# A change to a kernel

A Trainium2 kernel in Tile. Each change is traced through the code before it is run; then its result is given, and at the end why.

## The inputs

From the reference program:

~~~python
D_MODEL = 1024
BATCH = 1
SEQ = 256
DEPTH = 2
EPS = 1e-6
A_HEADS = 8
A_DHEAD = 64
A_QK = A_HEADS * 2 * A_DHEAD
A_V = A_HEADS * 2 * A_DHEAD
Q_BLOCK = 128
M_HEADS = 8
M_DQK = 64
M_DV = 128
M_QK = M_HEADS * M_DQK
M_V = M_HEADS * M_DV
CONV_K = 4
CHUNK = 64
F_BIAS_OFFSET = 3.0
D_FF = 2816
FFN_SCALE = 0.5
SPLIT_SIZES = [A_QK, A_QK, A_V, M_QK, M_QK, M_V, M_V, M_HEADS, M_HEADS, 2 * D_MODEL]
SPLIT_IDX = [int(v) for v in np.cumsum(SPLIT_SIZES)[:-1]]
C_IN = int(sum(SPLIT_SIZES))
kernel_name = "hybrid_diffattn_mlstm_macaron"
_drawn_inputs = setup_inputs
def setup_inputs(seed: int = 0) -> dict:
    key = jax.random.key(seed)
    ks = iter(jax.random.split(key, 32))
    L = DEPTH
    def nrm(shape, scale):
        return scale * jax.random.normal(next(ks), shape, jnp.float32)
    def gain(shape):
        return 1.0 + nrm(shape, 0.05)
    return {
        "x": nrm((BATCH, SEQ, D_MODEL), 1.0),
        "ffn1_norm_pre": gain((L, D_MODEL)),
        "ffn1_w_gu": nrm((L, D_MODEL, 2 * D_FF), D_MODEL ** -0.5),
        "ffn1_w_down": nrm((L, D_FF, D_MODEL), D_FF ** -0.5),
        "ffn1_norm_post": gain((L, D_MODEL)),
        "mix_norm_pre": gain((L, D_MODEL)),
        "w_in": nrm((L, D_MODEL, C_IN), D_MODEL ** -0.5),
        "attn_lam_q1": nrm((L, A_DHEAD), 0.1),
        "attn_lam_k1": nrm((L, A_DHEAD), 0.1),
        "attn_lam_q2": nrm((L, A_DHEAD), 0.1),
        "attn_lam_k2": nrm((L, A_DHEAD), 0.1),
        "attn_norm_w": gain((L, 2 * A_DHEAD)),
        "conv_w": nrm((L, CONV_K, 2 * M_QK), CONV_K ** -0.5),
        "conv_b": nrm((L, 2 * M_QK), 0.02),
        "igate_b": nrm((L, M_HEADS), 0.1),
        "fgate_b": F_BIAS_OFFSET + nrm((L, M_HEADS), 0.5),
        "mlstm_norm_w": gain((L, M_HEADS, M_DV)),
        "w_proj_a": nrm((L, A_V, D_MODEL), A_V ** -0.5),
        "w_proj_m": nrm((L, M_V, D_MODEL), M_V ** -0.5),
        "gate_b": nrm((L, 2 * D_MODEL), 0.01),
        "w_out": nrm((L, D_MODEL, D_MODEL), D_MODEL ** -0.5),
        "mix_norm_post": gain((L, D_MODEL)),
        "ffn2_norm_pre": gain((L, D_MODEL)),
        "ffn2_w_gu": nrm((L, D_MODEL, 2 * D_FF), D_MODEL ** -0.5),
        "ffn2_w_down": nrm((L, D_FF, D_MODEL), D_FF ** -0.5),
        "ffn2_norm_post": gain((L, D_MODEL)),
    }
def setup_inputs(seed=0):
    import zlib
    import numpy as np
    out = dict(_drawn_inputs(seed))
    spreads = {}
    factors = {'attn_lam_q2': 3.45, 'conv_b': 3.218, 'igate_b': 64.0, 'gate_b': 8.0}
    for name, (base, spread) in spreads.items():
        noise = np.random.default_rng([zlib.crc32(name.encode()), seed]).standard_normal(out[name].shape)
        drawn = base * np.exp(spread * noise) if base else spread * noise
        out[name] = __import__('jax').numpy.asarray(drawn.astype(out[name].dtype))
    for name, factor in factors.items():
        out[name] = (out[name] * factor).astype(out[name].dtype)
    return out
~~~

## The kernel

This version passes the check below. Parts that the changes do not touch are left out, as marked.

~~~python
import heapq
import math
from contextlib import ExitStack
import concourse.bass as bass
import concourse.tile as tile
from concourse import mybir
from concourse.masks import make_identity
from concourse._compat import with_exitstack
F32 = mybir.dt.float32
F32R = mybir.dt.float32r
BF16 = mybir.dt.bfloat16
AF = mybir.ActivationFunctionType
ALU = mybir.AluOpType
AX = mybir.AxisListType
P = 128
D = 1024
KD = D // P
T = 2
FF = 2816
FC = 256
NCH = FF // FC
H = 8
EPS = 1e-6
NEG = -1e30
AHEAD = 4
RAW_BUFS = 5
W_BUFS = 8
MM_NS = 216
TR_NS = 107
ATT_STEP0 = 7000
ATT_STEP1 = 5000
REC_STEP = 3500
COLS = 49
class WeightStream:
    def __init__(self, nc, raw, hi, lo):
        self.nc, self.raw, self.hi, self.lo = nc, raw, hi, lo
        self.specs, self.index, self.done, self.next = [], {}, {}, 0
    def add(self, key, src, dims):
        self.index[key] = len(self.specs)
        self.specs.append((src, dims))
    def _emit(self, i):
# ... lines 42 to 47 left out
        raw = self.raw.tile([P, D], F32, tag="raw", name=f"raw{i}")
# ... lines 49 to 51 left out
        hi = self.hi.tile([P, D], F32R, tag="whi", name=f"whi{i}")
        lo = self.lo.tile([P, D], F32R, tag="wlo", name=f"wlo{i}")
# ... lines 54 to 56 left out
    def load_to(self, n):
        while self.next < min(n, len(self.specs)):
            self._emit(self.next)
            self.next += 1
    def get(self, key):
        i = self.index[key]
        self.load_to(i + AHEAD + 1)
        return self.done[i]
class Flow:
    def __init__(self):
        self.now, self.heap, self.count = 0, [], 0
    def spawn(self, gen, wait):
        task = [False]
        self._push(wait, gen, task)
        return task
    def _push(self, wait, gen, task):
        heapq.heappush(self.heap, (self.now + wait, self.count, gen, task))
        self.count += 1
    def step(self):
        ready, _, gen, task = heapq.heappop(self.heap)
        self.now = max(self.now, ready)
        try:
            cost, wait = next(gen)
        except StopIteration:
            task[0] = True
            return
        self.now += cost
        self._push(wait, gen, task)
    def ran(self, n):
        self.now += MM_NS * n
        while self.heap and self.heap[0][0] <= self.now:
            self.step()
    def need(self, *tasks):
        while not all(t[0] for t in tasks):
            self.step()
@with_exitstack
def kernel_body(ctx: ExitStack, tc: tile.TileContext, I, out):
    nc = tc.nc
    x_in = I["x"]
    L = I["w_in"].shape[0]
    ctx.enter_context(tc.manual_schedule(engines={mybir.EngineType.PE}))
    flow = Flow()
    const = ctx.enter_context(tc.tile_pool(name="const", bufs=1))
    big = ctx.enter_context(tc.tile_pool(name="big", bufs=13))
    xtp = ctx.enter_context(tc.tile_pool(name="xtp", bufs=1))
    raw_pool = ctx.enter_context(tc.tile_pool(name="raw", bufs=RAW_BUFS))
    hi_pool = ctx.enter_context(tc.tile_pool(name="whi", bufs=W_BUFS))
    lo_pool = ctx.enter_context(tc.tile_pool(name="wlo", bufs=W_BUFS))
    w4 = ctx.enter_context(tc.tile_pool(name="w4", bufs=5))
    wb = ctx.enter_context(tc.tile_pool(name="wb", bufs=2))
    w2 = ctx.enter_context(tc.tile_pool(name="w2", bufs=4))
    w1 = ctx.enter_context(tc.tile_pool(name="w1", bufs=6))
    sm = ctx.enter_context(tc.tile_pool(name="sm", bufs=3))
    acc = ctx.enter_context(tc.tile_pool(name="acc", bufs=2, space=bass.MemoryType.PSUM))
    mm = ctx.enter_context(tc.tile_pool(name="mm", bufs=2, space=bass.MemoryType.PSUM))
    tr = ctx.enter_context(tc.tile_pool(name="tr", bufs=2, space=bass.MemoryType.PSUM))
    def bt(nm, dt=F32, n=D):
        return big.tile([P, n], dt, tag="big", name=nm)
    W = WeightStream(nc, raw_pool, hi_pool, lo_pool)
    def add_ffn(l, n):
        gu, dn = I[f"ffn{n}_w_gu"][l], I[f"ffn{n}_w_down"][l]
        guv = gu.rearrange("(k p) (g f) -> p k g f", p=P, g=2)
        for c in range(NCH):
            for kp in range(KD // 2):
                src = [(guv[:, 2 * kp + j, :, c * FC:(c + 1) * FC], (j,)) for j in range(2)]
                W.add((l, n, "gu", c, kp), src, (2, 2, FC))
            for k in range(2 * c - 2, 2 * c if c < NCH - 1 else 2 * NCH):
                if k >= 0:
                    W.add((l, n, "dn", k), [(dn[k * P:(k + 1) * P, :], ())], (D,))
    C0 = dict(q=0, k=1024, v=2048, mq=3072, mk=3584, mv=4096, mo=5120, gate=6144, gl=6160)
    CHUNKS = [("q", 0), ("k", 0), ("va", 0), ("vg", 0), ("q", 1), ("k", 1), ("v", 1), ("mq", 0), ("mk", 0),
              ("mv", 0), ("mv", 1), ("mo", 0), ("mo", 1)]
    GLC = [("gl", 0), ("gl", 1), ("gl", 2), ("gl", 3)]
    SHAPES = {"va": (4, 256), "vg": (3, 272)}
    def add_chunk(l, c):
        w = I["w_in"][l].rearrange("(k p) c -> p k c", p=P)
        nk, n = SHAPES.get(c[0], (2, 512))
        for k in range(0, KD, nk):
            kk = min(nk, KD - k)
            ks = slice(k, k + kk)
            if c[0] == "vg":
                src = [(w[:, ks, 2304:2560], (slice(None), slice(0, 256))),
                       (w[:, ks, 6144:6160], (slice(None), slice(256, 272)))]
            else:
# ... lines 141 to 143 left out
    def add_proj(l, n):
        for k in range(KD):
            W.add((l, n, k), [(I[n][l, k * P:(k + 1) * P, :], ())], (D,))
# ... lines 147 to 156 left out
    x = const.tile([P, T, D], F32, name="x")
    first_row = const.tile([KD, P], F32, name="first_row")
    for hh in range(2):
# ... lines 160 to 166 left out
    ident = const.tile([P, P], F32, name="ident")
    make_identity(nc, ident)
    nhalf = const.tile([P, 16], F32, name="nhalf")
    nc.gpsimd.memset(nhalf, -0.5)
    qmask = const.tile([P, P], F32, name="qmask")
# ... lines 172 to 174 left out
    smask = const.tile([P, P], F32, name="smask")
# ... lines 176 to 178 left out
    econst = const.tile([P, 16], F32, name="econst")
    nc.gpsimd.memset(econst, math.e)
    ones_h = const.tile([H, 256], F32, name="ones_h")
    nc.gpsimd.memset(ones_h, 1.0)
    cols = const.tile([P, L * COLS], F32, name="cols")
    lamn = const.tile([P, L], F32, name="lamn")
    gbias = const.tile([P, L, 2 * H], F32, name="gbias")
    def small_operands():
        rows = sm.tile([L * COLS, P], F32, tag="rows", name="rows", bufs=1)
        lamv = w2.tile([P, L, 4, 64], F32, tag="w2", name="lamv")
# ... lines 189 to 199 left out
        pc = tr.tile([P, 512], F32, tag="tr", name="pcols")
        nc.tensor.transpose(out=pc[:, :L * COLS], in_=rows, identity=ident[:L * COLS, :L * COLS])
        nc.vector.tensor_copy(cols, pc[:, :L * COLS])
        for l in range(L):
# ... lines 204 to 206 left out
            dots = sm.tile([P, 2], F32, tag="dots", name=f"dots{l}", bufs=2)
            prod = w1.tile([P, 2, 64], F32, tag="w1", name=f"prod{l}")
# ... lines 209 to 211 left out
            ex = sm.tile([P, 2], F32, tag="dots", name=f"lamexp{l}", bufs=2)
# ... lines 213 to 216 left out
    def row(ap, nm):
        b = wb.tile([P, D], F32, tag="wb", name=nm)
        nc.sync.dma_start(out=b, in_=ap.partition_broadcast(P))
        return b
    def split_out(dst_h, dst_l, src):
        nc.scalar.copy(dst_h, src)
        nc.vector.tensor_tensor(dst_l, src, dst_h.bitcast(F32), op=ALU.subtract)
    def scaled_split_out(dst_h, dst_l, src, w):
        nc.scalar.activation(dst_h, src, AF.Copy, scale=w)
        nc.vector.scalar_tensor_tensor(dst_l, src, w, dst_h.bitcast(F32), op0=ALU.mult, op1=ALU.subtract)
    def new_xT(t, nm):
        return tuple(xtp.tile([P, KD, P], F32R, tag=f"xT{p}{t}", name=f"{nm}{p}{t}") for p in "hl")
    def transposes(src, g, nm):
        pt = tr.tile([P, 4, P], F32, tag="tr", name=f"{nm}p{g}")
        for j in range(4):
            k = 4 * g + j
            nc.tensor.transpose(out=pt[:, j, :], in_=src[:, k * P:(k + 1) * P], identity=ident)
        return pt
    def transposed(src, xT, nm):
        for g in range(2):
            pt = transposes(src, g, nm)
            split_out(xT[0][:, 4 * g:4 * g + 4, :], xT[1][:, 4 * g:4 * g + 4, :], pt)
            yield 4 * TR_NS, 300
    def squares(src, scale, nm, halves):
        ss = sm.tile([P, 2], F32, tag="ss", name=f"{nm}_ss")
        for hh in halves:
            junk = w2.tile([P, 512], BF16, tag="junk", name=f"{nm}_j{hh}", bufs=2)
            nc.scalar.activation(junk, src[:, 512 * hh:512 * hh + 512], AF.Square, scale=scale,
                                 accum_out=ss[:, hh:hh + 1])
        return ss
    def rsqrt(dst, ss, eps, nm):
        v = sm.tile([P, 1], F32, tag="rv", name=f"{nm}_v")
        nc.gpsimd.tensor_scalar(v, ss[:, 0:1], ss[:, 1:2], eps, op0=ALU.add, op1=ALU.add)
        nc.gpsimd.tensor_tensor(dst, v, nhalf[:, 0:1], op=ALU.pow)
    def inverse_rms(t, rt, nm):
        ss = squares(x[:, t, :], 1.0 / 32.0, nm, range(2))
        rsqrt(rt[:, t:t + 1], ss, EPS, nm)
    class Sublayer:
        def __init__(self, i, post, pre):
            self.post_row, self.pre_row = post, pre
            self.nm = f"s{i + 1}"
        def begin(self):
            self.post = self.pre = None
            if self.pre_row is not None:
                self.rt = sm.tile([P, T], F32, tag="rt", name=f"{self.nm}rt", bufs=2)
                self.xT, self.tasks = [None] * T, [None] * T
        def load(self):
            self.post = row(self.post_row, f"{self.nm}post")
            if self.pre_row is not None:
                self.pre = row(self.pre_row, f"{self.nm}pre")
        def prepare(self, t):
            if self.pre is not None:
                self.xp = w4.tile([P, D], F32, tag="w4", name=f"{self.nm}xp{t}")
                for hh in range(2):
                    s = slice(512 * hh, 512 * hh + 512)
                    nc.vector.tensor_tensor(self.xp[:, s], x[:, t, s], self.pre[:, s], op=ALU.mult)
            self.yw = w4.tile([P, D], F32, tag="w4", name=f"{self.nm}yw{t}")
            self.xw = w4.tile([P, D], F32, tag="w4", name=f"{self.nm}xw{t}") if self.pre is not None else None
            self.ss = sm.tile([P, 2], F32, tag="ss", name=f"{self.nm}ss{t}")
        def half(self, t, y, hh, scale):
            s = slice(512 * hh, 512 * hh + 512)
            junk = w2.tile([P, 512], BF16, tag="junk", name=f"{self.nm}_j{t}{hh}", bufs=2)
            nc.scalar.activation(junk, y[:, s], AF.Square, scale=scale, accum_out=self.ss[:, hh:hh + 1])
            nc.vector.tensor_tensor(self.yw[:, s], y[:, s], self.post[:, s], op=ALU.mult)
            if self.pre is not None:
                nc.vector.tensor_tensor(self.xw[:, s], self.yw[:, s], self.pre[:, s], op=ALU.mult)
        def finish(self, t):
            r = sm.tile([P, 1], F32, tag="rr", name=f"{self.nm}r{t}")
            rsqrt(r, self.ss, 4.0 * EPS, f"{self.nm}y{t}")
            hs = [slice(512 * hh, 512 * hh + 512) for hh in range(2)]
            if self.pre is not None:
                for s in hs:
                    nc.vector.scalar_tensor_tensor(self.xw[:, s], self.xw[:, s], r, self.xp[:, s],
                                                   op0=ALU.mult, op1=ALU.add)
                self.xT[t] = new_xT(t, f"{self.nm}xT")
                self.tasks[t] = flow.spawn(transposed(self.xw, self.xT[t], f"{self.nm}xT{t}"), 2200)
            for s in hs:
                nc.vector.scalar_tensor_tensor(x[:, t, s], self.yw[:, s], r, x[:, t, s], op0=ALU.mult, op1=ALU.add)
                if self.pre is None:
                    nc.sync.dma_start(out=out[0, t * P:(t + 1) * P, s], in_=x[:, t, s])
            if self.pre is not None:
                inverse_rms(t, self.rt, f"{self.nm}n{t}")
    def mm3(ps, s, w, first, last):
        sh, sl = s
        wh, wl = w
        nc.tensor.matmul(ps, lhsT=sh, rhs=wh, start=first, stop=False)
        nc.tensor.matmul(ps, lhsT=sh, rhs=wl, start=False, stop=False)
        nc.tensor.matmul(ps, lhsT=sl, rhs=wh, start=False, stop=last)
        flow.ran(3)
    def dense(y, s, w, first, last, halves=(0, 1)):
        for hh in halves:
            c = slice(512 * hh, 512 * hh + 512)
            mm3(y[:, c], s, (w[0][:, c], w[1][:, c]), first, last)
    def dense_tail(ys, n, ks, operand, weights, prepare, half, finish):
        for t in range(T):
            prepare(t)
            for hh in range(2):
                for k in ks:
                    dense(ys[t], operand(t, k), weights(k), k == 0, k == n - 1, (hh,))
                half(t, ys[t], hh)
            finish(t)
    def ffn(l, n, sub_in, so):
        ys = [acc.tile([P, D], F32, tag="acc", name=f"y{l}{n}_{t}") for t in range(T)]
        hT = {}
        tasks = {}
        def hidden(c, t, hh):
            pt = tr.tile([P, 2, P], F32, tag="tr", name=f"hp{l}{n}_{c}_{t}")
            for j in range(2):
                nc.tensor.transpose(out=pt[:, j, :], in_=hh[:, j * P:(j + 1) * P], identity=ident)
            split_out(hT[c][0][:, t], hT[c][1][:, t], pt)
            yield 2 * TR_NS, 0
        def gu(c):
            for t in range(T):
                if c == 0:
                    flow.need(sub_in.tasks[t])
                xh, xl = sub_in.xT[t]
                rt = sub_in.rt[:, t:t + 1]
                ps = mm.tile([P, 512], F32, tag="mm", name=f"gu{l}{n}_{c}_{t}")
                for k in range(KD):
                    w = [p[:, k % 2].rearrange("p g f -> p (g f)") for p in W.get((l, n, "gu", c, k // 2))]
                    mm3(ps, (xh[:, k, :], xl[:, k, :]), w, k == 0, k == KD - 1)
                if t == 0:
                    hT[c] = [big.tile([P, T, 2, P], F32R, tag="big", name=f"hT{p}{l}{n}_{c}") for p in "hl"]
                sg = w1.tile([P, FC], F32, tag="w1", name=f"sg{l}{n}_{c}_{t}")
                nc.scalar.activation(sg, ps[:, 0:FC], AF.Silu, scale=rt)
                hh = w1.tile([P, FC], F32, tag="w1", name=f"hh{l}{n}_{c}_{t}")
                nc.vector.scalar_tensor_tensor(hh, ps[:, FC:], rt, sg, op0=ALU.mult, op1=ALU.mult)
                tasks[c, t] = flow.spawn(hidden(c, t, hh), 1700)
        def operand(t, k):
            c, j = divmod(k, 2)
            flow.need(tasks[c, t])
            return hT[c][0][:, t, j, :], hT[c][1][:, t, j, :]
        def weights(k):
            return W.get((l, n, "dn", k))
        for c in range(NCH):
            gu(c)
            if 1 <= c < NCH - 1:
                for k in (2 * c - 2, 2 * c - 1):
                    for t in range(T):
                        dense(ys[t], operand(t, k), weights(k), k == 0, False)
            if c == 0:
                so.load()
        dense_tail(ys, 2 * NCH, range(2 * NCH - 4, 2 * NCH), operand, weights, so.prepare,
                   lambda t, y, hh: so.half(t, y, hh, 1.0 / 16.0), so.finish)
    def mix(l, sub_in, so):
        cb = l * COLS
        rt = sub_in.rt
        rq = sm.tile([P, T], F32, tag="rq", name=f"rq{l}", bufs=2)
        rh = sm.tile([P, T], F32, tag="rh", name=f"rh{l}", bufs=2)
        def chunk(c, handle):
            nk, n = SHAPES.get(c[0], (2, 512))
            for t in range(T):
                if c == CHUNKS[0]:
                    flow.need(sub_in.tasks[t])
                    nc.vector.tensor_scalar_mul(rq[:, t:t + 1], rt[:, t:t + 1], 0.125)
                    nc.vector.tensor_scalar_mul(rh[:, t:t + 1], rt[:, t:t + 1], 0.5)
                xh, xl = sub_in.xT[t]
                ps = mm.tile([P, 512], F32, tag="mm", name=f"in{l}_{c[0]}{c[1]}_{t}")
                for k in range(KD):
                    w = [p[:, k % nk] for p in W.get((l, "in", c, k // nk))]
                    mm3(ps[:, :n], (xh[:, k, :], xl[:, k, :]), w, k == 0, k == KD - 1)
                handle(t, ps)
        def proj(n, sT, tasks):
            ys = [acc.tile([P, D], F32, tag="acc", name=f"{n}{l}_{t}") for t in range(T)]
            def operand(t, k):
                flow.need(*tasks[t])
                return sT(t, k)
            def weights(k):
                return W.get((l, n, k))
            for t in range(T):
                for k in range(KD // 2):
                    dense(ys[t], operand(t, k), weights(k), k == 0, False)
            return ys, KD, range(KD // 2, KD), operand, weights
        qT, kT, v, qk, mv, hm, mo, sel = ({} for _ in range(8))
        yaT, ymT = {}, {}
        joins = {}
        tasks = {}
        def to_T(dst, scale, g, nm):
            dst[g] = bt(f"{nm}T{l}_{g}").rearrange("p (h q) -> p h q", h=4)
            def turn(t, s):
                pt = tr.tile([P, 4, P], F32, tag="tr", name=f"{nm}p{l}_{g}_{t}")
                for j in range(4):
                    nc.tensor.transpose(out=pt[:, j, :], in_=s[:, j * P:(j + 1) * P], identity=ident)
                nc.vector.tensor_copy(dst[g][:, :, t * P:(t + 1) * P], pt)
                yield 4 * TR_NS, 600
            def handle(t, ps):
                s = w2.tile([P, 512], F32, tag="w2", name=f"{nm}{l}_{g}_{t}")
                nc.scalar.activation(s, ps, AF.Copy, scale=scale[:, t:t + 1])
                tasks[nm, g, t] = flow.spawn(turn(t, s), 1200)
            return handle
        gsb = sm.tile([P, T, 2 * H], F32, tag="gsb", name=f"gsb{l}", bufs=1)
        nMh = sm.tile([H, 384], F32R, tag="nMh", name=f"nMh{l}", bufs=1)
        nMl = sm.tile([H, 384], F32R, tag="nMl", name=f"nMl{l}", bufs=1)
        gtok = sm.tile([P, T, H], F32, tag="gtok", name=f"gtok{l}", bufs=1)
        em = sm.tile([P, T, H], F32, tag="em", name=f"em{l}", bufs=1)
        def gates():
            def s16(nm):
                return sm.tile([P, T, H], F32, tag="s16", name=f"{nm}{l}", bufs=8)
# ... lines 415 to 430 left out
            gp = tr.tile([P, 512], F32, tag="tr", name=f"gp{l}")
# ... lines 432 to 434 left out
            gT = w2.tile([H, 512], F32, tag="w2", name=f"gT{l}")
            F, g, M, m = (w1.tile([H, 256], F32, tag="w1", name=f"{n}{l}") for n in ("Fc", "gg", "Mx", "mt"))
# ... lines 437 to 445 left out
            sel[0] = sm.tile([H, H], F32R, tag="sel", name=f"sel{l}", bufs=1)
            nc.vector.tensor_copy(sel[0], ident[0:H, 0:H])
            yield 4 * TR_NS, 6000
            gp2 = tr.tile([P, 512], F32, tag="tr", name=f"gp2{l}")
# ... lines 450 to 457 left out
            yield 4 * TR_NS, 1000
        def v0(half):
            def handle(t, ps):
                dst = v[0][:, t, 2 * half:2 * half + 2, :].rearrange("p h d -> p (h d)")
                nc.scalar.activation(dst, ps[:, 0:256], AF.Copy, scale=rt[:, t:t + 1])
                if half:
                    nc.vector.scalar_tensor_tensor(gsb[:, t, :], ps[:, 256:272], rt[:, t:t + 1], gbias[:, l, :],
                                                   op0=ALU.mult, op1=ALU.add)
            return handle
        def v1(t, ps):
            nc.scalar.activation(v[1][:, t].rearrange("p h d -> p (h d)"), ps, AF.Copy, scale=rt[:, t:t + 1])
        def group_norm(src, g, mul, eps, nm):
            sq = w4.tile([P, T, 4, P], F32, tag="w4", name=f"{nm}sq{l}_{g}")
            nc.scalar.activation(sq, src, AF.Square)
            ss = sm.tile([P, 8], F32, tag="ss8", name=f"{nm}ss{l}_{g}")
            nc.vector.reduce_sum(ss, sq.rearrange("p t h v -> p (t h) v"), axis=AX.X)
            nc.vector.tensor_scalar(ss, ss, mul, eps, op0=ALU.mult, op1=ALU.add)
            r = sm.tile([P, 8], F32, tag="rr8", name=f"{nm}r{l}_{g}")
            nc.gpsimd.tensor_tensor(r, ss, nhalf[:, :8], op=ALU.pow)
            nc.vector.tensor_tensor(src, src, r.rearrange("p (t h) -> p t h", t=T).unsqueeze(3).broadcast_to([P, T, 4, P]),
                                    op=ALU.mult)
        def join(key, n, then, wait):
            joins[key] = joins.get(key, 0) + 1
            if joins[key] == n:
                tasks[key] = flow.spawn(then, wait)
        def attend(h, o):
            g, hh = divmod(h, 4)
            nm = f"{l}_{h}"
            q, k, va = qT[g], kT[g], v[g]
            S = acc.tile([P, 2, 512], F32, tag="acc", name=f"S{nm}")
            for mp in range(2):
                r = slice(64 * mp, 64 * mp + 64)
                nc.tensor.matmul(S[:, mp, 0:2 * P], lhsT=q[r, hh, P:2 * P], rhs=k[r, hh, :], start=True, stop=True)
            for mp in range(2):
                r = slice(64 * mp, 64 * mp + 64)
                nc.tensor.matmul(S[:, mp, 2 * P:3 * P], lhsT=q[r, hh, 0:P], rhs=k[r, hh, 0:P], start=True, stop=True)
            d1 = S[:, :, 0:2 * P]
            d0 = S[:, :, 2 * P:3 * P]
            dg = S[:, :, P:3 * P].rearrange("p m (b k) -> p m b k", b=2)
            nc.vector.tensor_tensor(dg, dg, qmask.unsqueeze(1).unsqueeze(1).broadcast_to([P, 2, 2, P]), op=ALU.add)
            nmx = sm.tile([P, T, 2], F32, tag="nmx", name=f"nmx{nm}")
            nc.vector.tensor_reduce(nmx[:, 1, :], d1, axis=AX.X, op=ALU.max, negate=True)
            nc.vector.tensor_reduce(nmx[:, 0, :], d0, axis=AX.X, op=ALU.max, negate=True)
            p1 = w2.tile([P, 2, 2 * P], F32, tag="w2", name=f"p1{nm}")
            p0 = w1.tile([P, 2, P], F32, tag="w1", name=f"p0{nm}")
            sums = sm.tile([P, T, 2], F32, tag="sums", name=f"sums{nm}")
            for mp in range(2):
                nc.scalar.activation(p1[:, mp, :], d1[:, mp, :], AF.Exp, bias=nmx[:, 1, mp:mp + 1],
                                     accum_out=sums[:, 1, mp:mp + 1])
                nc.scalar.activation(p0[:, mp, :], d0[:, mp, :], AF.Exp, bias=nmx[:, 0, mp:mp + 1],
                                     accum_out=sums[:, 0, mp:mp + 1])
            rec = sm.tile([P, T, 2], F32, tag="rec", name=f"rec{nm}")
            nc.vector.reciprocal(rec, sums)
            ratio = sm.tile([P, T], F32, tag="ratio", name=f"ratio{nm}")
            nc.vector.scalar_tensor_tensor(ratio, sums[:, :, 0], lamn[:, l:l + 1], rec[:, :, 1],
                                           op0=ALU.mult, op1=ALU.mult)
            a = w1.tile([P, 3, P], F32, tag="w1", name=f"a{nm}")
            nc.vector.scalar_tensor_tensor(a[:, 0, :], p0[:, 1, :], ratio[:, 0:1], p0[:, 0, :],
                                           op0=ALU.mult, op1=ALU.add)
            nc.vector.scalar_tensor_tensor(a[:, 1:3, :].rearrange("p b k -> p (b k)"), p1[:, 1, :],
                                           ratio[:, 1:2], p1[:, 0, :], op0=ALU.mult, op1=ALU.add)
            yield 1280, 7500
            pt = tr.tile([P, 3, P], F32, tag="tr", name=f"apt{nm}")
            for j in range(3):
                nc.tensor.transpose(out=pt[:, j, :], in_=a[:, j, :], identity=ident)
            aT = w1.tile([P, 3, P], F32, tag="w1", name=f"aT{nm}")
            nc.scalar.copy(aT, pt)
            yield 3 * TR_NS, 1800
            po = tr.tile([P, T, P], F32, tag="tr", name=f"po{nm}")
            nc.tensor.matmul(po[:, 0, :], lhsT=aT[:, 0, :], rhs=va[:, 0, hh, :], start=True, stop=True)
            nc.tensor.matmul(po[:, 1, :], lhsT=aT[:, 1, :], rhs=va[:, 0, hh, :], start=True, stop=False)
            nc.tensor.matmul(po[:, 1, :], lhsT=aT[:, 2, :], rhs=va[:, 1, hh, :], start=False, stop=True)
            nc.vector.tensor_tensor(o[:, :, hh, :], po, rec[:, :, 0:1].broadcast_to([P, T, P]), op=ALU.mult)
            join(("ya", g), 4, attended(g, o), 0)
            yield 640, 0
        def attended(g, o):
            group_norm(o, g, 1.0 / P, EPS, "on")
            yield 0, 6000
            yaT[g] = tuple(bt(f"ya{p}{l}_{g}", F32R).rearrange("p (t h q) -> p t h q", t=T, h=4) for p in "hl")
            for t in range(T):
                pt = tr.tile([P, 4, P], F32, tag="tr", name=f"ypt{l}_{g}_{t}")
                for j in range(4):
                    nc.tensor.transpose(out=pt[:, j, :], in_=o[:, t, j, :], identity=ident)
                yh, yl = (z[:, t].rearrange("p h q -> p (h q)") for z in yaT[g])
                scaled_split_out(yh, yl, pt.rearrange("p h q -> p (h q)"), cols[:, cb + 40:cb + 41])
                yield 4 * TR_NS, 0
        def conv(c, base):
            s = w4.tile([P, T, 512], F32, tag="w4", name=f"{c[0]}{l}")
            def turn():
                for jp in range(2):
                    pt = tr.tile([P, 2, T * P], F32, tag="tr", name=f"{c[0]}p{l}_{jp}")
# ... lines 549 to 555 left out
                    for j in range(2):
                        i = base + 2 * jp + j
                        w = [cols[:, cb + 8 * n + i:cb + 8 * n + i + 1] for n in range(4)]
                        bias = cols[:, cb + 32 + i:cb + 33 + i]
                        y = w1.tile([P, T * P], F32, tag="w1", name=f"cv{l}_{i}")
                        nc.scalar.activation(y, pt[:, j, :], AF.Identity, scale=w[3], bias=bias)
                        for n in (2, 1, 0):
                            o = 3 - n
                            nc.vector.scalar_tensor_tensor(y[:, o:], pt[:, j, :T * P - o], w[n], y[:, o:],
                                                           op0=ALU.mult, op1=ALU.add)
                        th = w1.tile([P, T * P], F32, tag="w1", name=f"ct{l}_{i}")
                        nc.scalar.activation(th, y, AF.Tanh, scale=0.5)
                        nc.vector.scalar_tensor_tensor(qk[jp][:, base // 2 + j, :], th, 1.0, y, op0=ALU.add, op1=ALU.mult)
                    yield 4 * TR_NS, 3500
            def handle(t, ps):
                nc.scalar.activation(s[:, t, :], ps, AF.Copy, scale=rt[:, t:t + 1])
                if t == 1:
                    tasks[c[0]] = flow.spawn(turn(), 1500)
            chunk(c, handle)
        def to_mv(g):
            mv[g] = bt(f"mv{l}_{g}", n=T * 4 * (P + 1)).rearrange("p (t h v) -> p t h v", t=T, h=4)
            nc.gpsimd.memset(mv[g][:, :, :, P:], 1.0)
            def handle(t, ps):
                nc.scalar.activation(mv[g][:, t, :, 0:P], ps.rearrange("p (h d) -> p h d", h=4), AF.Copy,
                                     scale=rt[:, t:t + 1])
            return handle
        def recur(h):
            g, hh = divmod(h, 4)
            nm = f"{l}_{h}"
            z = acc.tile([P, 2, 512], F32, tag="acc", name=f"z{nm}")
            A, S = z[:, 0, :], z[:, 1, :]
            nc.tensor.matmul(A[:, 0:384], lhsT=sel[0][:, h:h + 1].broadcast_to([H, P]), rhs=nMh, start=True, stop=False)
            nc.tensor.matmul(A[:, 0:384], lhsT=sel[0][:, h:h + 1].broadcast_to([H, P]), rhs=nMl, start=False, stop=True)
            r = slice(64 * (h % 2), 64 * (h % 2) + 64)
            qc, kc = qk[g][r, hh // 2, :], qk[g][r, 2 + hh // 2, :]
            nc.tensor.matmul(S[:, 0:256], lhsT=kc[:, 0:P], rhs=qc, start=True, stop=True)
            nc.tensor.matmul(S[:, 256:384], lhsT=kc[:, P:], rhs=qc[:, P:], start=True, stop=True)
            dg = A.rearrange("p (a b) -> p a b", a=2)[:, :, 0:P]
            nc.vector.tensor_tensor(dg, dg, smask.unsqueeze(1).broadcast_to([P, 2, P]), op=ALU.add)
            p = w1.tile([P, 384], F32, tag="w1", name=f"mp{nm}")
            nc.scalar.activation(p[:, 0:256], A[:, 0:256], AF.Exp, bias=gtok[:, 0, h:h + 1])
            nc.scalar.activation(p[:, 256:384], A[:, 256:384], AF.Exp, bias=gtok[:, 1, h:h + 1])
            ps = w1.tile([P, 384], F32, tag="w1", name=f"mps{nm}")
            nc.vector.tensor_tensor(ps, S[:, 0:384], p, op=ALU.mult)
            yield 960, 4500
            m = mv[g]
            num = tr.tile([P, T, 256], F32, tag="tr", name=f"num{nm}")
            e = P + 1
            nc.tensor.matmul(num[:, 0, 0:e], lhsT=ps[:, 0:P], rhs=m[:, 0, hh, :], start=True, stop=True)
            nc.tensor.matmul(num[:, 1, 0:e], lhsT=ps[:, P:2 * P], rhs=m[:, 0, hh, :], start=True, stop=False)
            nc.tensor.matmul(num[:, 1, 0:e], lhsT=ps[:, 2 * P:], rhs=m[:, 1, hh, :], start=False, stop=True)
            dn = sm.tile([P, T], F32, tag="dn", name=f"dn{nm}")
            nc.vector.tensor_tensor(dn, num[:, :, P], em[:, :, h], op=ALU.max)
            nc.vector.scalar_tensor_tensor(dn, num[:, :, P], -1.0, dn, op0=ALU.mult, op1=ALU.max)
            rc = sm.tile([P, T], F32, tag="rc", name=f"rc{nm}")
            nc.vector.reciprocal(rc, dn)
            if g not in hm:
                hm[g] = bt(f"hm{l}_{g}").rearrange("p (t h v) -> p t h v", t=T, h=4)
            nc.vector.tensor_tensor(hm[g][:, :, hh, :], num[:, :, 0:P], rc.unsqueeze(2).broadcast_to([P, T, P]),
                                    op=ALU.mult)
            join(("hm", g), 4, normed(g), 0)
            yield 640, 0
        def normed(g):
            group_norm(hm[g], g, 4.0 / P, 4.0 * EPS, "hn")
            join(("ym", g), 2, gated(g), 5000)
            yield 0, 0
        def gated(g):
# ... lines 623 to 627 left out
            for t in range(T):
                pt = tr.tile([P, 4, P], F32, tag="tr", name=f"mpt{l}_{g}_{t}")
# ... lines 630 to 635 left out
        def to_mo(g):
            mo[g] = bt(f"mo{l}_{g}").rearrange("p (t h v) -> p t h v", t=T, h=4)
            def handle(t, ps):
                nc.scalar.activation(mo[g][:, t].rearrange("p h d -> p (h d)"), ps, AF.Tanh, scale=rh[:, t:t + 1])
                if t == 1:
                    join(("ym", g), 2, gated(g), 1000)
            return handle
        def spread(first, heads, start, step):
            for i, h in enumerate(heads):
                flow.spawn(first(h), start + step * i)
        def need_joined(key):
            while key not in tasks:
                flow.step()
            flow.need(tasks[key])
# ... lines 650 to 656 left out
        o0 = w4.tile([P, T, 4, P], F32, tag="w4", name=f"o{l}_0")
# ... lines 658 to 663 left out
        o1 = w4.tile([P, T, 4, P], F32, tag="w4", name=f"o{l}_1")
# ... lines 665 to 668 left out
        need_joined(("ya", 1))
        flow.need(tasks["gates"], tasks["mq"], tasks["mk"])
        spread(recur, range(0, 4), 500, REC_STEP)
        chunk(("mv", 1), to_mv(1))
# ... lines 673 to 676 left out
        def gate_row(i):
            b = w2.tile([P, 512], F32, tag="gb", name=f"gb{l}_{i}", bufs=2)
            nc.sync.dma_start(out=b, in_=I["gate_b"][l, 512 * i:512 * i + 512].partition_broadcast(P))
            return b
        gb = [gate_row(0), gate_row(1)]
        ma, gm = {}, {}
        def to_ma(t, y, hh):
            s = slice(512 * hh, 512 * hh + 512)
            nc.scalar.copy(ma[t][:, s], y[:, s])
        def ma_tile(t):
            ma[t] = bt(f"ma{l}_{t}")
        dense_tail(*proj("w_proj_a", lambda t, k: tuple(z[:, t, k % 4, :] for z in yaT[k // 4]), [(), ()]),
                   ma_tile, to_ma, lambda t: None)
        def to_gate(i):
            s = slice(512 * (i % 2), 512 * (i % 2) + 512)
            def handle(t, ps):
                z = w2.tile([P, 512], F32, tag="w2", name=f"gz{l}_{i}_{t}")
                nc.vector.scalar_tensor_tensor(z, ps, rt[:, t:t + 1], gb[i], op0=ALU.mult, op1=ALU.add)
                if i < 2:
                    nc.scalar.activation(z, z, AF.Tanh, scale=0.5)
                    nc.vector.scalar_tensor_tensor(ma[t][:, s], z, 1.0, ma[t][:, s], op0=ALU.add, op1=ALU.mult)
                else:
                    if i == 2:
                        gm[t] = bt(f"gm{l}_{t}")
                    nc.scalar.activation(gm[t][:, s], z, AF.Tanh, scale=0.5)
            return handle
        for i in range(4):
            chunk(("gl", i), to_gate(i))
# ... lines 705 to 707 left out
        need_joined(("ym", 1))
        mT, merged, u = [None] * T, [[None], [None]], {}
        def u_tile(t):
            u[t] = w4.tile([P, D], F32, tag="w4", name=f"mu{l}_{t}")
        def merge(t, y, hh):
            s = slice(512 * hh, 512 * hh + 512)
            nc.vector.scalar_tensor_tensor(u[t][:, s], gm[t][:, s], 1.0, y[:, s], op0=ALU.add, op1=ALU.mult)
            nc.vector.tensor_tensor(u[t][:, s], u[t][:, s], ma[t][:, s], op=ALU.add)
        def merge_done(t):
            mT[t] = new_xT(t, f"mT{l}")
            merged[t][0] = flow.spawn(transposed(u[t], mT[t], f"mT{l}_{t}"), 1700)
        dense_tail(*proj("w_proj_m", lambda t, k: tuple(z[:, t, k % 4, :] for z in ymT[k // 4]), [(), ()]),
                   u_tile, merge, merge_done)
        dense_tail(*proj("w_out", lambda t, k: tuple(z[:, k, :] for z in mT[t]), merged),
                   so.prepare, lambda t, y, hh: so.half(t, y, hh, 1.0 / 32.0), so.finish)
    norms = (("ffn1_norm_pre", "ffn1_norm_post"), ("mix_norm_pre", "mix_norm_post"),
             ("ffn2_norm_pre", "ffn2_norm_post"))
    order = [(l, n) for l in range(L) for n in range(3)]
    subs = []
    for i, (l, n) in enumerate(order):
        after = order[i + 1] if i + 1 < len(order) else None
        subs.append(Sublayer(i, I[norms[n][1]][l], I[norms[after[1]][0]][after[0]] if after else None))
    sub = Sublayer(-1, None, I["ffn1_norm_pre"][0])
    sub.begin()
    first_cols = const.tile([P, KD], F32, name="first_cols")
    def first(t):
        if t == 0:
            pc = tr.tile([P, 512], F32, tag="tr", name="pfirst")
            nc.tensor.transpose(out=pc[:, :KD], in_=first_row, identity=ident[:KD, :KD])
            nc.vector.tensor_copy(first_cols, pc[:, :KD])
        for g in range(2):
            pt = transposes(x[:, t, :], g, f"x0T{t}")
            for j in range(4):
                k = 4 * g + j
                scaled_split_out(sub.xT[t][0][:, k, :], sub.xT[t][1][:, k, :], pt[:, j, :], first_cols[:, k:k + 1])
            yield 4 * TR_NS, 500
    for t in range(T):
        sub.xT[t] = new_xT(t, "x0T")
        sub.tasks[t] = flow.spawn(first(t), 0 if t == 0 else 4000)
# ... lines 747 to 757 left out
_INS = ["x", "ffn1_norm_pre", "ffn1_w_gu", "ffn1_w_down", "ffn1_norm_post", "mix_norm_pre", "w_in",
# ... lines 759 to 761 left out
_OUTS = [((1, 256, 1024), "float32")]
def kernel(**inputs):
# ... lines 764 to 770 left out
    for name in _INS:
        a = _np.ascontiguousarray(inputs[name])
        arrays[f"in_{name}_dram"] = a
        args[name] = nc.dram_tensor(f"in_{name}_dram", a.shape, _mybir.dt.from_np(a.dtype), kind="ExternalInput").ap()
    shape, dtype = _OUTS[0]
    out = nc.dram_tensor("out_0_dram", shape, _mybir.dt.from_np(_np.dtype(dtype)), kind="ExternalOutput").ap()
# ... lines 777 to 781 left out
~~~

## The check

Each version is built for the chip and then run in the instruction-level simulator with its race detector on. The run must end, and the outputs must be finite and agree with the reference within bounds. A version can fail by a data race, a semaphore race, a deadlock, NaN or inf, wrong values, a read of memory that it has not written, or a refusal by the build. The simulator fills memory that was never written with NaN and refuses most reads of bytes that still belong to an earlier tile. Tile gives a tile its slot at its first write; tiles of one tag take their slots in the order in which the code first writes them, while other ready work may be reordered; a deadlock over slots is found when the kernel is built. The race detector takes semaphore waits and drains, with what follows from them, as order. Queue order serves between TensorE's matmuls and transposes, except in the row-tile case below; on another engine it does not order a compute instruction's write after an earlier compute instruction's read, whatever the distance. It also counts as data races, when nothing orders them, two engines on one PSUM bank and 32-partition quadrant, reads included; two matmuls from different row tiles of one tiling mode into one bank and quadrant; and two Pool instructions in which different Q7 cores both read or both write the same 16 partitions, the cores being counted from each operand's start partition. A wait on an engine's compute instruction covers its earlier compute instructions. Most reads of SBUF or PSUM bytes last written under another tensor's name are refused, padding included.

## Change 1, to the kernel above

~~~diff
--- before.py
+++ after.py
@@ -107,7 +107,7 @@
     w2 = ctx.enter_context(tc.tile_pool(name="w2", bufs=4))
     w1 = ctx.enter_context(tc.tile_pool(name="w1", bufs=6))
     sm = ctx.enter_context(tc.tile_pool(name="sm", bufs=3))
-    acc = ctx.enter_context(tc.tile_pool(name="acc", bufs=2, space=bass.MemoryType.PSUM))
+    acc = ctx.enter_context(tc.tile_pool(name="acc", bufs=4, space=bass.MemoryType.PSUM))
     mm = ctx.enter_context(tc.tile_pool(name="mm", bufs=2, space=bass.MemoryType.PSUM))
     tr = ctx.enter_context(tc.tile_pool(name="tr", bufs=2, space=bass.MemoryType.PSUM))
     def bt(nm, dt=F32, n=D):
@@ -276,26 +276,32 @@
         def half(self, t, y, hh, scale):
             s = slice(512 * hh, 512 * hh + 512)
             junk = w2.tile([P, 512], BF16, tag="junk", name=f"{self.nm}_j{t}{hh}", bufs=2)
-            nc.scalar.activation(junk, y[:, s], AF.Square, scale=scale, accum_out=self.ss[:, hh:hh + 1])
-            nc.vector.tensor_tensor(self.yw[:, s], y[:, s], self.post[:, s], op=ALU.mult)
+            nc.scalar.activation(junk, y, AF.Square, scale=scale, accum_out=self.ss[:, hh:hh + 1])
+            nc.vector.tensor_tensor(self.yw[:, s], y, self.post[:, s], op=ALU.mult)
             if self.pre is not None:
                 nc.vector.tensor_tensor(self.xw[:, s], self.yw[:, s], self.pre[:, s], op=ALU.mult)
         def finish(self, t):
             r = sm.tile([P, 1], F32, tag="rr", name=f"{self.nm}r{t}")
             rsqrt(r, self.ss, 4.0 * EPS, f"{self.nm}y{t}")
             hs = [slice(512 * hh, 512 * hh + 512) for hh in range(2)]
-            if self.pre is not None:
+            def update(s):
+                nc.vector.scalar_tensor_tensor(x[:, t, s], self.yw[:, s], r, x[:, t, s], op0=ALU.mult, op1=ALU.add)
+            if self.pre is None:
                 for s in hs:
-                    nc.vector.scalar_tensor_tensor(self.xw[:, s], self.xw[:, s], r, self.xp[:, s],
-                                                   op0=ALU.mult, op1=ALU.add)
-                self.xT[t] = new_xT(t, f"{self.nm}xT")
-                self.tasks[t] = flow.spawn(transposed(self.xw, self.xT[t], f"{self.nm}xT{t}"), 2200)
+                    update(s)
+                    nc.sync.dma_start(out=out[0, t * P:(t + 1) * P, s], in_=x[:, t, s])
+                return
             for s in hs:
-                nc.vector.scalar_tensor_tensor(x[:, t, s], self.yw[:, s], r, x[:, t, s], op0=ALU.mult, op1=ALU.add)
-                if self.pre is None:
-                    nc.sync.dma_start(out=out[0, t * P:(t + 1) * P, s], in_=x[:, t, s])
-            if self.pre is not None:
+                nc.vector.scalar_tensor_tensor(self.xw[:, s], self.xw[:, s], r, self.xp[:, s],
+                                               op0=ALU.mult, op1=ALU.add)
+            xw, xT = self.xw, new_xT(t, f"{self.nm}xT")
+            def task():
+                yield from transposed(xw, xT, f"{self.nm}xT{t}")
+                for s in hs:
+                    update(s)
                 inverse_rms(t, self.rt, f"{self.nm}n{t}")
+            self.xT[t] = xT
+            self.tasks[t] = flow.spawn(task(), 2200)
     def mm3(ps, s, w, first, last):
         sh, sl = s
         wh, wl = w
@@ -303,20 +309,22 @@
         nc.tensor.matmul(ps, lhsT=sh, rhs=wl, start=False, stop=False)
         nc.tensor.matmul(ps, lhsT=sl, rhs=wh, start=False, stop=last)
         flow.ran(3)
+    def new_y(nm):
+        return [acc.tile([P, 512], F32, tag="acc", name=f"{nm}_{hh}") for hh in range(2)]
     def dense(y, s, w, first, last, halves=(0, 1)):
         for hh in halves:
             c = slice(512 * hh, 512 * hh + 512)
-            mm3(y[:, c], s, (w[0][:, c], w[1][:, c]), first, last)
+            mm3(y[hh], s, (w[0][:, c], w[1][:, c]), first, last)
     def dense_tail(ys, n, ks, operand, weights, prepare, half, finish):
         for t in range(T):
             prepare(t)
             for hh in range(2):
                 for k in ks:
                     dense(ys[t], operand(t, k), weights(k), k == 0, k == n - 1, (hh,))
-                half(t, ys[t], hh)
+                half(t, ys[t][hh], hh)
             finish(t)
     def ffn(l, n, sub_in, so):
-        ys = [acc.tile([P, D], F32, tag="acc", name=f"y{l}{n}_{t}") for t in range(T)]
+        ys = [new_y(f"y{l}{n}_{t}") for t in range(T)]
         hT = {}
         tasks = {}
         def hidden(c, t, hh):
@@ -377,7 +385,7 @@
                     mm3(ps[:, :n], (xh[:, k, :], xl[:, k, :]), w, k == 0, k == KD - 1)
                 handle(t, ps)
         def proj(n, sT, tasks):
-            ys = [acc.tile([P, D], F32, tag="acc", name=f"{n}{l}_{t}") for t in range(T)]
+            ys = [new_y(f"{n}{l}_{t}") for t in range(T)]
             def operand(t, k):
                 flow.need(*tasks[t])
                 return sT(t, k)
@@ -484,27 +492,25 @@
             g, hh = divmod(h, 4)
             nm = f"{l}_{h}"
             q, k, va = qT[g], kT[g], v[g]
-            S = acc.tile([P, 2, 512], F32, tag="acc", name=f"S{nm}")
+            S = [acc.tile([P, 512], F32, tag="acc", name=f"S{nm}_{mp}") for mp in range(2)]
             for mp in range(2):
                 r = slice(64 * mp, 64 * mp + 64)
-                nc.tensor.matmul(S[:, mp, 0:2 * P], lhsT=q[r, hh, P:2 * P], rhs=k[r, hh, :], start=True, stop=True)
-            for mp in range(2):
-                r = slice(64 * mp, 64 * mp + 64)
-                nc.tensor.matmul(S[:, mp, 2 * P:3 * P], lhsT=q[r, hh, 0:P], rhs=k[r, hh, 0:P], start=True, stop=True)
-            d1 = S[:, :, 0:2 * P]
-            d0 = S[:, :, 2 * P:3 * P]
-            dg = S[:, :, P:3 * P].rearrange("p m (b k) -> p m b k", b=2)
-            nc.vector.tensor_tensor(dg, dg, qmask.unsqueeze(1).unsqueeze(1).broadcast_to([P, 2, 2, P]), op=ALU.add)
+                nc.tensor.matmul(S[mp][:, 0:2 * P], lhsT=q[r, hh, P:2 * P], rhs=k[r, hh, :], start=True, stop=True)
+                nc.tensor.matmul(S[mp][:, 2 * P:3 * P], lhsT=q[r, hh, 0:P], rhs=k[r, hh, 0:P], start=True, stop=True)
             nmx = sm.tile([P, T, 2], F32, tag="nmx", name=f"nmx{nm}")
-            nc.vector.tensor_reduce(nmx[:, 1, :], d1, axis=AX.X, op=ALU.max, negate=True)
-            nc.vector.tensor_reduce(nmx[:, 0, :], d0, axis=AX.X, op=ALU.max, negate=True)
             p1 = w2.tile([P, 2, 2 * P], F32, tag="w2", name=f"p1{nm}")
             p0 = w1.tile([P, 2, P], F32, tag="w1", name=f"p0{nm}")
             sums = sm.tile([P, T, 2], F32, tag="sums", name=f"sums{nm}")
             for mp in range(2):
-                nc.scalar.activation(p1[:, mp, :], d1[:, mp, :], AF.Exp, bias=nmx[:, 1, mp:mp + 1],
+                d1 = S[mp][:, 0:2 * P]
+                d0 = S[mp][:, 2 * P:3 * P]
+                dg = S[mp][:, P:3 * P].rearrange("p (b k) -> p b k", b=2)
+                nc.vector.tensor_tensor(dg, dg, qmask.unsqueeze(1).broadcast_to([P, 2, P]), op=ALU.add)
+                nc.vector.tensor_reduce(nmx[:, 1, mp:mp + 1], d1, axis=AX.X, op=ALU.max, negate=True)
+                nc.vector.tensor_reduce(nmx[:, 0, mp:mp + 1], d0, axis=AX.X, op=ALU.max, negate=True)
+                nc.scalar.activation(p1[:, mp, :], d1, AF.Exp, bias=nmx[:, 1, mp:mp + 1],
                                      accum_out=sums[:, 1, mp:mp + 1])
-                nc.scalar.activation(p0[:, mp, :], d0[:, mp, :], AF.Exp, bias=nmx[:, 0, mp:mp + 1],
+                nc.scalar.activation(p0[:, mp, :], d0, AF.Exp, bias=nmx[:, 0, mp:mp + 1],
                                      accum_out=sums[:, 0, mp:mp + 1])
             rec = sm.tile([P, T, 2], F32, tag="rec", name=f"rec{nm}")
             nc.vector.reciprocal(rec, sums)
@@ -582,8 +588,7 @@
         def recur(h):
             g, hh = divmod(h, 4)
             nm = f"{l}_{h}"
-            z = acc.tile([P, 2, 512], F32, tag="acc", name=f"z{nm}")
-            A, S = z[:, 0, :], z[:, 1, :]
+            A, S = (acc.tile([P, 512], F32, tag="acc", name=f"{n}{nm}") for n in ("zA", "zS"))
             nc.tensor.matmul(A[:, 0:384], lhsT=sel[0][:, h:h + 1].broadcast_to([H, P]), rhs=nMh, start=True, stop=False)
             nc.tensor.matmul(A[:, 0:384], lhsT=sel[0][:, h:h + 1].broadcast_to([H, P]), rhs=nMl, start=False, stop=True)
             r = slice(64 * (h % 2), 64 * (h % 2) + 64)
@@ -682,7 +687,7 @@
         ma, gm = {}, {}
         def to_ma(t, y, hh):
             s = slice(512 * hh, 512 * hh + 512)
-            nc.scalar.copy(ma[t][:, s], y[:, s])
+            nc.scalar.copy(ma[t][:, s], y)
         def ma_tile(t):
             ma[t] = bt(f"ma{l}_{t}")
         dense_tail(*proj("w_proj_a", lambda t, k: tuple(z[:, t, k % 4, :] for z in yaT[k // 4]), [(), ()]),
@@ -711,7 +716,7 @@
             u[t] = w4.tile([P, D], F32, tag="w4", name=f"mu{l}_{t}")
         def merge(t, y, hh):
             s = slice(512 * hh, 512 * hh + 512)
-            nc.vector.scalar_tensor_tensor(u[t][:, s], gm[t][:, s], 1.0, y[:, s], op0=ALU.add, op1=ALU.mult)
+            nc.vector.scalar_tensor_tensor(u[t][:, s], gm[t][:, s], 1.0, y, op0=ALU.add, op1=ALU.mult)
             nc.vector.tensor_tensor(u[t][:, s], u[t][:, s], ma[t][:, s], op=ALU.add)
         def merge_done(t):
             mT[t] = new_xT(t, f"mT{l}")
~~~

### Trace

1. Hunks in order.
 - `acc` pool: `bufs` 2 to 4.
 - `Sublayer.half`: reads `y` whole (a 512-column tile) in place of `y[:, s]`.
 - `Sublayer.finish`: the residual update of `x` and `inverse_rms` move into a generator `task`, run after `transposed`; the last sublayer returns early. Touches `x`, `self.yw`, `self.xw`, `xT`, `rt`, tags `w4`, `rr`, `ss`.
 - `new_y`, `dense`, `dense_tail`: each y becomes two [P, 512] tiles.
 - `ffn`, `proj`: use `new_y`.
 - `attend`: S becomes two one-bank tiles; mask, max and exp go per map.
 - `recur`: z becomes tiles A and S.
 - `to_ma`, `merge`: read `y` whole.

2. PSUM space. A [P, 512] F32 tile is 2048 bytes, one bank. `acc` held 2 tiles of two banks and now holds 4 of one: 4 banks both ways. `mm` has 2 and `tr` has 2, so the total is 8 of 8. Fits.

3. Slots of `acc` in `ffn` and `proj`. `new_y` for t = 0 and 1 makes four tiles, written first in the order y0_0, y0_1, y1_0, y1_1 through `dense(ys[t], ..., k == 0, False)`. Four slots hold four tiles. Each is read once in `half`, `to_ma` or `merge` and is then free, so the next user can start. No cycle follows from these lines.

4. `dense` operands. `mm3(y[hh], s, (w[0][:, c], w[1][:, c]), ...)` writes 512 columns from 512 weight columns, one bank. `start` comes only at k == 0 per bank, and one group lives in each bank, so no `first_mm` clears another group's bits. `half(t, ys[t][hh], hh)` passes the matching tile, and `y` has the 512 columns of `junk` and of `self.yw[:, s]`. Shapes close.

5. `attend`. For mp = 0, rows 0..63 write `S[0]`; for mp = 1, rows 64..127 write `S[1]`. Do two row tiles meet in one bank? Each bank sees only one row tile, and a reused slot must wait for the vector and scalar readers of the old tile. The second `start=True` in a bank clears bits, not data, as the Trainium skill's PSUM page states, and the first 256 columns were complete after one matmul. Columns 0..383 are written. `dg = S[mp][:, P:3 * P]` is 256 columns viewed as (2, 128), matching the broadcast of `qmask`. `nmx[:, 1, mp:mp + 1]` is [P, 1], written before its exp. Values are the same as before the change.

6. `recur`. A and S are two tiles. A gets 384 columns. `dg = A.rearrange("p (a b) -> p a b", a=2)[:, :, 0:P]` covers columns 0..127 and 256..383, all written. S is read at 0:384. Fine.

7. `finish`, captures. The spawned generator reads `xw` and `xT` as locals taken at spawn, and `t`, `r`, `hs` as locals of this call. But `update` says `scalar_tensor_tensor(x[:, t, s], self.yw[:, s], r, x[:, t, s], ...)`: `self.yw` is an attribute looked up when the generator runs. Is it still this t's tile then?

8. The calls in `dense_tail`: for t = 0, `finish(0)` spawns the task with wait 2200. Nothing steps the flow before the next iteration calls `prepare(1)`, which runs `self.yw = w4.tile(..., name=f"{self.nm}yw{t}")`. So on every path the t = 0 task sees yw1. The old code issued the update inside `finish(0)`, while `self.yw` was yw0. yw0 is now never read for the residual of token tile 0.

9. When does it run? Take the first sublayer, ffn1 of layer 0, with `ks` = 18..21 and the clock counted from `finish(0)`. Each `mm3` adds 3 * 216 = 648. The hidden tasks of chunk 10 were needed by `operand`, and tile 0's eight tail `mm3` calls came before, so the printed lines leave only this task pending.
 - t = 1, hh = 0: 648, 1296, 1944, 2592. At 2592 >= 2200 the first `next` emits g = 0 of `transposed`; the clock goes to 2592 + 428 = 3020, ready again at 3320.
 - `half(1, y1_0, 0)` writes yw1 columns 0..511.
 - t = 1, hh = 1, k = 18: 3668 >= 3320, g = 1 is emitted; clock 4096, ready at 4396.
 - k = 19: 4744 >= 4396. The generator resumes, `transposed` ends, and both `update(s)` calls are issued.
 - k = 20 and 21 follow, and only then `half(1, y1_1, 1)` writes yw1 columns 512..1023.

10. So `update(slice(512, 1024))` for t = 0 is issued with `in0 = yw1[:, 512:1024]` before the only writer of those columns. Can Tile put it after the writer? No: Tile tracks dependencies in code order, so the later write is a write after this read and waits for it. The bytes are unwritten under yw1's name on every schedule. `update(slice(0, 512))` reads written columns, but of the wrong token tile.

11. What do those bytes hold? w4 has 5 slots; xp0, yw0, xw0, xp1, yw1 are the first five tiles in the printed lines. By yw1's first write, yw0 and perhaps xp0 are free, so yw1 gets either a fresh slot, which the simulator filled with NaN, or a recycled one, which still holds another tile's bytes. Which one the allocator takes does not show. Either way the read is of memory that yw1 never wrote.

12. Remaining points of `finish`. The t = 1 task: after `finish(1)` no further `prepare` runs on this Sublayer object, so `self.yw` is yw1 and that update is right. `self.rt` is one tile for both t, so its late lookup is harmless. `flow.need(sub_in.tasks[t])` in `gu` and `chunk` puts the update and `inverse_rms` before the first use of `rt` for that t. `x` is next read in the following sublayer's `prepare`, later still. The last sublayer has `self.pre is None` and updates at once, correctly.

13. `w4` pressure with the later reader. xw1 is the sixth tile and takes a slot freed by xp0 or yw0, both of whose last readers lie in tile 0's `half` and `finish`. No deadlock from it.

14. Lines in `_emit`, `conv`, `gated`, `gates`, `small_operands` and `turn` are left out; none is needed for the finding.

15. Weighing. The PSUM split into one-bank tiles holds up. The deferred `update` binds `self.yw` too late: certain on every schedule, and met in the first sublayer. The first half of the read gives wrong values and the second half reads columns not yet written. The unwritten read is refused before any comparison with the reference could be made, so a read of unwritten or stale memory is forecast, with NaN as the nearest alternative and wrong values behind it.

Verdict before the run: it reads memory that it has not written, or goes out of bounds (chance of passing: 2 in 100).

### Result

The version read memory that it had not written, or went out of bounds.

~~~text
RuntimeError: Attempt to read data for sbuf tensor s1yw1_1755 (id: 329) accessed memory that's uninitialized
~~~

## Trying a fix

Steps 7 to 10 found this. The message's s1yw1 is the tile that `self.yw` names for sublayer s1 after `prepare(1)`; the deferred t = 0 `update` reads its unwritten half. The repair must bind each call's own tile inside `finish`, keeping the deferral.

~~~diff
--- before.py
+++ after.py
@@ -285,6 +285,7 @@
             rsqrt(r, self.ss, 4.0 * EPS, f"{self.nm}y{t}")
             hs = [slice(512 * hh, 512 * hh + 512) for hh in range(2)]
+            yw = self.yw
             def update(s):
-                nc.vector.scalar_tensor_tensor(x[:, t, s], self.yw[:, s], r, x[:, t, s], op0=ALU.mult, op1=ALU.add)
+                nc.vector.scalar_tensor_tensor(x[:, t, s], yw[:, s], r, x[:, t, s], op0=ALU.mult, op1=ALU.add)
             if self.pre is None:
                 for s in hs:
~~~

`finish(0)` runs before `prepare(1)`, so `yw` is yw0, fully written by both halves. The new risk is that yw0 stays live into token tile 1's tail. Tag `w4` has 5 slots for six tiles, but xp0 is last read in `finish(0)`, so xw1 can take its slot without waiting for the deferred update. The one-bank tiles add no PSUM bank. A second fault hidden behind the first remains possible but unlikely. Chance of passing: 90 in 100.

The patched version passed the check.

The run confirms that the refused read is gone and that the outputs agree with the reference; the patched version was not run on a chip. The patch cures the fault: token tile 0's update reads its own tile, and the deferral and the one-bank tiles stay. It gives up no part of the change, and the printed code shows no other place to mend. No run tested the PSUM hunks alone.

## Why change 1 failed

The deciding rule is Python's: an attribute is looked up when a generator's body runs, not when the generator is spawned, and the code shows the rebinding in between. Before the change the same update was issued inside `finish(0)`, ahead of `prepare(1)`. A chip would be harmed too (not run): by the code, token tile 0 would take tile 1's `yw` in its first 512 columns and unrelated bytes in the rest.

The trace in hindsight. The forecast was right, by the real cause. Steps 7 to 10 decided it: the attribute lookup, the rebinding in `prepare(1)`, and the clock. The recount agrees: 2592, 3020, 3320, 3668, 4096, 4396, 4744. The clock takes it, as step 9 says of the printed lines, that no other task is pending; the lines left out before the first `ffn` could only be assumed to add none.

Step 12 is false in "`x` is next read in the following sublayer's `prepare`": `inverse_rms`, in the same task, reads `x[:, t, :]` through `squares` right after the updates. The forecast did not rest on this. Step 3 is loose in "Each is read once in `half`": `half` reads `y` in the `AF.Square` activation and again in the product with `self.post`. Nothing rested on that either.

Step 11 left open whether the slot was fresh or recycled. The wrong values that step 15 expects in the first half share the cause, and the patched version, which agrees with the reference, does not have them.

To carry over. When inline code is moved into a deferred generator or closure, check every attribute or enclosing variable it reads for a rebinding between the spawn and the step that runs it, and compare that step with the writes of the newly bound tile.
